# A change to a kernel

A Trainium2 kernel in raw Bass. Each change is traced through the code before it is run; then its result is given, and at the end why.

## The inputs

From the reference program:

~~~python
D_MODEL = 2048
BATCH = 1
SEQ = 512
DEPTH = 2
DEC_BATCH = 8
DEC_SEQ = 1
PAST_LEN = 2048
PAGE_SIZE = 128
N_EVEN = (DEPTH + 1) // 2
N_ODD = DEPTH // 2
BRANCH = D_MODEL // 2
HA = 4
DVA = BRANCH // HA
DKA = DVA // 2
GLA_RANK = 16
GLA_TAU = 16.0
GLA_CHUNK = 64
HB = 4
DVB = BRANCH // HB
DKB = DVB // 2
RET_CHUNK = 128
ROPE_BASE = 10000.0
HC = 8
DC = BRANCH // HC
SB_BLOCK = 128
SB_OFFSET_NEAR = 4.0
SB_OFFSET_FAR = 10.0
DG = 8
DGC = BRANCH // DG
D_CHUNK = 128
RMS_EPS = 1e-6
EVEN_SIZES = (HA * DKA, HA * DKA, HA * DVA, GLA_RANK, HA * DVA, HB * DKB, HB * DKB, HB * DVB, HB * DVB)
ODD_SIZES = (HC * DC, HC * DC, HC * DC, HC * DC, BRANCH, BRANCH, BRANCH)
W_EVEN = HA * DVA + HB * DVB
W_ODD = HC * DC + BRANCH
kernel_name = 'hybrid_gla_retnet_stickbreak_chunkmlp_step'
~~~

The reference program's inputs, by name, type and shape:

~~~text
x_prompt: float32 [1, 512, 2048]
x_sample: float32 [8, 1, 2048]
state_gla: float32 [1, 8, 4, 128, 256]
state_ret: float32 [1, 8, 4, 128, 256]
cache_k: float32 [1, 160, 128, 8, 128]
cache_v: float32 [1, 160, 128, 8, 128]
page_table: int32 [8, 16]
c_prompt: float32 [1, 2048]
c_sample: float32 [8, 2048]
e_norm_g: float32 [1, 2048]
e_w_ada: float32 [1, 2048, 6144]
e_b_ada: float32 [1, 6144]
e_w_in: float32 [1, 2048, 6160]
e_w_a2: float32 [1, 16, 512]
e_b_a: float32 [1, 512]
e_gla_norm_g: float32 [1, 1024]
e_ret_norm_g: float32 [1, 1024]
e_w_out: float32 [1, 2048, 2048]
o_norm_g: float32 [1, 2048]
o_w_ada: float32 [1, 2048, 6144]
o_b_ada: float32 [1, 6144]
o_w_in: float32 [1, 2048, 7168]
o_q_norm_g: float32 [1, 128]
o_k_norm_g: float32 [1, 128]
o_sb_offset: float32 [1, 8]
o_v_norm_g: float32 [1, 1024]
o_w_s: float32 [1, 8, 128, 128]
o_b_s: float32 [1, 8, 128]
o_w_out: float32 [1, 2048, 2048]
~~~

## The kernel

This version passes the check below. Parts that the changes do not touch are left out, as marked.

~~~python
from contextlib import ExitStack
import numpy as np
import concourse.bass as bass
from concourse import mybir
F32 = mybir.dt.float32
F32R = mybir.dt.float32r
I32 = mybir.dt.int32
ALU = mybir.AluOpType
ACT = mybir.ActivationFunctionType
P = 128
D = 2048
KC = D // P
# ... lines 13 to 22 left out
HC = 8
# ... lines 24 to 55 left out
def constants():
# ... lines 57 to 66 left out
        m, last = to_mid[:, n * CH], upto[:, n * CH + CH - 1]
# ... lines 68 to 74 left out
    pick = np.zeros((P, HC))
    for q in range(4):
        for e in range(2):
            pick[32 * q + 2 * q + e, 4 * e + q] = 1.0
    c["pick"] = pick
# ... lines 80 to 89 left out
    m, last = CH // 2, CH
# ... lines 91 to 97 left out
CHIP = ("ident", "cum_mid", "cum_small", "chunk_mask", "below", "from_key", "upto_t", "swap", "pick", "fold9")
def build(nc, a, o, cst):
    ctx = ExitStack()
    with ctx:
# ... lines 102 to 104 left out
        def s(name):
            if name not in sems:
                sems[name] = ctx.enter_context(nc.semaphore(name))
            return sems[name]
# ... lines 109 to 123 left out
        per_head = sb("per_head", [P, 3, HC])
# ... lines 125 to 145 left out
        S = region(2 * 256).rearrange("p (n d) -> p n d", n=2)
# ... lines 147 to 186 left out
        OS = region(64).rearrange("p (h b) -> p h b", h=HC)
        GS = region(64).rearrange("p (h b) -> p h b", h=HC)
# ... lines 189 to 191 left out
        orow = z[:, 0:256]
# ... lines 193 to 199 left out
        m012 = ctx.enter_context(nc.psum_tensor("m012", [P, 1536], F32))
        m3 = ctx.enter_context(nc.psum_tensor("m3", [P, 512], F32))
        M = [m012[:, 512 * n:512 * n + 512] for n in range(3)] + [m3[:, :]]
# ... lines 203 to 432 left out
        def _(pe):
            def mm(out, lhsT, rhs, start=True, stop=True):
                return pe.matmul(out, lhsT, rhs, start=start, stop=stop, skip_group_check=True)
# ... lines 436 to 443 left out
            def tile_unit(name, i, u, hh, par, stage, mix=None, turn_=None, part=(0, 8), half=None):
                b = unit_ready(name, i, u)
                turn_ = hh if turn_ is None else turn_
                for k in range(*part):
# ... lines 448 to 451 left out
                    for w, x in ((hi, act_hi), (hi, act_lo), (lo, act_hi)):
                        for h in range(2):
                            last = mm(pt[par][:, h, 0:HALF], w, x[:, c, HALF * h:HALF * h + HALF],
# ... lines 455 to 462 left out
            def mod_unit(name, i, u, k0, bank):
                sl, loaded = unit(name, i, u)
                pe.wait_ge(s(f"raw{sl}"), loaded)
                for k in range(2):
                    c = k0 + k
                    q = 32 * (c % 4)
                    last = mm(bank[q:q + 9, :], cond[:, c, :], raw[:, sl, 512 * k:512 * k + 512],
                              start=(c < 4), stop=(c >= 12))
                last.then_inc(s("pe_mod"), 1)
            def mod_fold(g, bank):
                pe.wait_ge(s("mod_row"), g + 1)
                for j in range(4):
                    last = mm(bank[:, 9 * j:9 * j + 9], mrow[:, P * j:P * j + P], cm["fold9"][:, :])
# ... lines 476 to 518 left out
            def feature_sum(src, big, small_, done):
                mm(big, ones[:, :], src[:, 0:T])
                mm(small_, ones[:, :], src[:, T:N]).then_inc(s(done), 1)
# ... lines 522 to 541 left out
            def decay_gates():
# ... lines 543 to 545 left out
                for t in range(3):
                    last = mm(M[t], ra_rows[:, P * t:P * t + P], wa2)
# ... lines 548 to 550 left out
                mm(M[0], ra_rows[:, 3 * P:4 * P], wa2)
                for h in range(HEADS):
                    last = mm(M[1][:, 8 * h:8 * h + 8], wa2[:, P * h:P * h + P], ra_rows[:, T:N])
                last.then_inc(s("la_x"), 1)
                yield
            def first0(i, gla):
# ... lines 557 to 572 left out
                if gla:
                    pe.wait_ge(s("lah"), i + 1)
                    for t in range(NT):
                        mm(M[0][:, P * t:P * t + P], lah[:, t, :], cm["cum_mid"][:, :])
                        last = mm(M[1][:, 6 * t:6 * t + 6], lah[:, t, :], cm["cum_small"][:, :])
                    last.then_inc(s("cum"), 1)
                else:
                    mm(M[0], cm["swap"][:, :], G[2][:, 0:T])
                    mm(M[1], cm["swap"][:, :], G[3][:, 0:T])
                    mm(M[2][:, 0:8], cm["swap"][:, :], G[2][:, T:N])
                    mm(M[2][:, 8:16], cm["swap"][:, :], G[3][:, T:N]).then_inc(s("swapped"), 1)
# ... lines 584 to 589 left out
                for t in range(NT):
                    last = mm(M[2][:, P * t:P * t + P], G[3][:, P * t:P * t + P], G[2][:, P * t:P * t + P])
# ... lines 592 to 595 left out
            def key_values(i, half):
# ... lines 597 to 599 left out
                    pe.wait_ge(s("ktok"), i + 1)
                for n in range(4 * half, 4 * half + 4):
                    r = CH * (n % 2)
                    last = mm(M[n % 2][:, 128 * (n % 4 - n % 2):128 * (n % 4 - n % 2) + 256],
                              ktok[r:r + CH, n // 2, :], vtok[r:r + CH, n // 2, :])
                last.then_inc(s("kv"), 1)
            def rest0(i):
                key_values(i, 1)
                yield
                pe.wait_ge(s("st_step"), i * 8 + 8)
                pe.wait_ge(s("sct"), i + 1)
                for e in range(2):
                    for q in range(4):
                        last = mm(M[2][32 * q:32 * q + 32, 256 * e:256 * e + 256], q32, st[:, 2 * q + e, :])
                last.then_inc(s("os"), 1)
                pe.wait_ge(s("s_step"), i * 8 + 8)
                pe.wait_ge(s("carry"), i * 7 + 7)
                for t in range(NT):
                    mm(M[t // 2][:, 256 * (t % 2):256 * (t % 2) + 256], sct[:, t, :], vtok[:, t, :],
                       start=(t % 2 == 0), stop=False)
                for n in range(1, NCH):
                    r, t = CH * (n % 2), n // 2
                    last = mm(M[t // 2][r:r + CH, 256 * (t % 2):256 * (t % 2) + 256], G[2][:, CH * n:CH * n + CH],
                              carry[:, n, :], start=False)
                last.then_inc(s("o"), 1)
                yield
                yield
                yield
                pe.wait_ge(s("o_n"), i + 1)
                for d in range(2):
                    for t in range(NT):
                        tr(M[d][:, P * t:P * t + P], rows[:, t, P * d:P * d + P])
                    for e in range(2):
                        last = mm(M[2][:, 8 * d + 4 * e:8 * d + 4 * e + 4], rows[:, 4 + e, P * d:P * d + P],
                                  cm["pick"][:, 4 * e:4 * e + 4])
                last.then_inc(s("o_t"), 1)
                yield
                yield
            def l0(i, mix, fine=()):
                walk("l0", i, L0_ORDER, i * 6 + T_L0, 1, group=i * 2 + 8, mix=mix, fine=fine)
                finish(mix)
            l0(0, passed(decay_gates(), first0(0, True)))
            with pe.Fori(1, HEADS) as i:
                l0(i, passed(rest0(i - 1), first0(i, True)))
            l0(HEADS, passed(rest0(HEADS - 1), first0(HEADS, False)))
            with pe.Fori(HEADS + 1, 2 * HEADS - 1) as i:
                l0(i, passed(rest0(i - 1), first0(i, False)))
            rest = rest0(2 * HEADS - 1)
            l0(2 * HEADS - 1, last_passed(rest0(2 * HEADS - 2), first0(2 * HEADS - 1, False), rest), FINE)
            for u, part in ((0, (0, 4)), (0, (4, 8)), (1, (0, 4)), (1, (4, 8)),
                            (2, (0, 6)), (3, (0, 6)), (2, (6, 8)), (3, (6, 8))):
                t, hh = OUT_FIRST[u]
                if hh == 0 and part[0] == 0:
                    pe.wait_ge(s("evac"), T_OUT0 + t - 1)
                tile_unit("out0", 0, u, hh, (T_OUT0 + t) % 2, 1 if t == 0 else None, part=part)
                if u == 0:
                    go_on(rest)
                if u == 1 and part[0] == 0:
                    finish(rest)
            with pe.Fori(1, 8) as j:
                walk("out0", j, OUT_ORDER, j * 2 + T_OUT0, T_OUT0 % 2)
            pe.wait_ge(s("x_sq"), 2)
            feature_sum(tmp[4], M[0], M[1][:, 0:8], "x_ss")
            def l1a_mix():
                for n in range(L1A_STEPS):
                    for r in range(4):
                        if n == Q_SUM[r]:
                            pe.wait_ge(s("q_sq"), r + 1)
                            for t in range(2):
                                mm(M[t], ones[:, :], tmp[t][:, 0:T])
                                last = mm(M[2][:, 8 * t:8 * t + 8], ones[:, :], tmp[t][:, T:N])
                            last.then_inc(s("q_ss"), 1)
                    if n == Q_SUM[3] + 2:
                        pe.wait_ge(s("q_col"), 1)
                        tr(M[1][0:64, 0:P], qcol).then_inc(s("q_t"), 1)
                    yield
            mix = l1a_mix()
            for j in range(4):
                walk("l1a", j, L1A_ORDER, j * 4 + T_L1A, T_L1A % 2, stage=2 if j == 0 else None, mix=mix)
            finish(mix)
# ... lines 680 to 686 stand in the diff
                if k == 0:
                    pe.wait_ge(s("s_weight"), i + 1)
                for p in (2 * k, 2 * k + 1):
                    slot = value_slot(p)
                    pe.wait_ge(s(f"page{slot}"), value_loads(i, p) * 16)
                    for q in range(4):
                        last = mm(M[3][32 * q:32 * q + NB, 0:256], wv[:, 8 * p:8 * p + 8],
                                  pages[:, slot, 256 * q:256 * q + 256], start=(p == 0), stop=(p == NPAGE - 1))
                    last.then_inc(s("v_free"), 1)
# ... lines 696 to 708 stand in the diff
                    feature_sum(tmp[4], M[0], M[1][:, 0:8], "vd_ss")
                value_pages(i, 0)
                yield
                pe.wait_ge(s("k_sq"), i + 1)
                if first:
                    pe.wait_ge(s("rv"), 1)
                else:
                    pe.wait_ge(s("gated"), i)
# ... lines 717 to 724 stand in the diff
                pe.wait_ge(s("evac"), i * 5 + (T_L1B + 2))
                pe.wait_ge(s("kn"), i + 1)
                for t in range(NT):
                    tr(M[0][:, P * t:P * t + P], G[0][:, P * t:P * t + P])
                    tr(M[1][:, P * t:P * t + P], G[1][:, P * t:P * t + P])
                    last = tr(M[2][:, P * t:P * t + P], tmp[2][:, P * t:P * t + P])
                last.then_inc(s("p1"), 1)
                value_pages(i, 2)
                yield
                pe.wait_ge(s("tok_a"), i + 1)
                pe.wait_ge(s("tok_v"), i + 1)
                for b in range(NT):
                    mm(m012[:, SB_OFF[b]:SB_OFF[b] + T - P * b], G[0][:, P * b:P * b + P], tmp[1][:, P * b:T])
                tr(M[2][0:NB, 256:256 + P], G[0][:, T:N])
                tr(M[2][0:NB, 384:384 + P], G[1][:, T:N]).then_inc(s("z"), 1)
                value_pages(i, 3)
                yield
                value_pages(i, 4)
                yield
                value_pages(i, 5)
                pe.wait_ge(s("rest"), i + 1)
                for b in range(NT):
                    off = SB_OFF[b]
                    last = mm(m012[:, off:off + T - P * b], cm["from_key"][:, :], za[:, off:off + T - P * b],
                              start=True, stop=(b == 3))
                    for l in range(b + 1, NT):
                        last = mm(m012[:, off + P * (l - b):off + T - P * b], ones[:, :],
                                  za[:, SB_OFF[l]:SB_OFF[l] + T - P * l], start=False, stop=(l == 3))
                last.then_inc(s("between"), 1)
                yield
                value_pages(i, 6)
                yield
                value_pages(i, 7)
                pe.wait_ge(s("weight"), i + 1)
                for b in range(NT):
                    mm(M[0][:, P * b:T], vtok1[:, b, :], za[:, SB_OFF[b]:SB_OFF[b] + T - P * b],
                       start=(b == 0), stop=(b == 3))
                for t in range(NT):
                    mm(M[1][:, P * t:P * t + P], vntok[:, t, :], wst, start=True, stop=False)
                    last = mm(M[1][:, P * t:P * t + P], ones[0:1, :], brow[0:1, 0:P], start=False, stop=True)
                last.then_inc(s("oc"), 1)
                yield
            def l1b(i, odd):
                mix = mix1(i)
                walk("l1b", i, L1B_ORDER, i * 5 + T_L1B, (T_L1B + odd) % 2, mix=mix)
                finish(mix)
            l1b(0, 0)
            with pe.Fori(0, 3) as n:
                l1b(n * 2 + 1, 1)
                l1b(n * 2 + 2, 0)
            l1b(7, 1)
            def last_pick():
                pick(8)
                yield
            def transposed(j, t):
                pe.wait_ge(s("evac"), j * 2 + (T_OUT1 + t + 1))
                if not (isinstance(j, int) and j == 0):
                    pe.wait_ge(s("yo"), j * 2 + (t - 1))
                    pe.wait_ge(s("ys"), j * 2 + (t - 1))
                y = G[2 + t]
                for q in range(NT):
                    tr(M[t][:, P * q:P * q + P], y[:, P * q:P * q + P])
                tr(M[2 + t][0:NB, 0:P], y[:, T:N]).then_inc(s("y1_t"), 1)
            def turn(j, first):
                yield
                if not first:
                    transposed(j - 1, 1)
                yield
                yield
                transposed(j, 0)
                yield
            mix = turn(0, True)
            go_on(mix)
            for u, (t, hh) in enumerate(OUT1_FIRST):
                if u % 2 == 0:
                    pe.wait_ge(s("evac"), T_OUT1 + t - 1)
                tile_unit("out1", 0, u, hh, (1 + t) % 2, 3 if t == 0 else None, last_pick() if u == 0 else None, u % 2)
                go_on(mix)
            walk("out1", 1, OUT_ORDER, T_OUT1 + 2, 1, mix=turn(1, False))
            with pe.Fori(2, 8) as j:
# ... lines 805 to 807 left out
        def _(act):
# ... lines 809 to 1102 left out
            act.wait_ge(s("g1_clamp"), HC)
            sigmoid(pair_c).then_inc(s("g1_sig"), 1)
            act.wait_ge(s("pe_tile"), tile_no("out1", 0, 0))
            for c in TAKE1:
                if c == TAKE1[0]:
                    act.wait_ge(s("gated"), HC - 1)
                if c == KC - 1:
                    act.wait_ge(s("gated"), HC)
# ... lines 1111 to 1113 left out
            act.wait_ge(s("kv_out"), 64 * HC)
# ... lines 1115 to 1137 left out
        def _(dve):
# ... lines 1139 to 1461 left out
            dve.wait_ge(s("act_ready"), 32)
            evac_first(0, 2)
            lo("out0", 0, 4)
            evac_first(1, 3)
            lo("out0", 0, 5)
            add_squares(0, 0, True)
            step.straight()
            with dve.Fori(1, 8) as j:
                step.body(j, 1, 4)
                out0(j)
            step.end(7, 4)
            add_squares(7, 1, last=True)
            for part in range(4):
                norm(1, part)
            dve.wait_ge(s("act_ready"), 48)
            dve.wait_ge(s("x1_out"), 16)
            step(dve.memset(tmp[4], 0.0))
            step.straight()
            def gelu_arg(y, x):
                step(ts_(y, y, 0.044715, 1.0, ALU.mult, ALU.add))
                step(stt(y, y, GELU, x, ALU.mult, ALU.mult))
                return ts_(y, y, -40.0, None, ALU.max)
            def key_page(b, p, to):
                if p == 0:
                    dve.wait_ge(s("qb"), b * 16 + 16)
                slot = key_slot(p)
                dve.wait_ge(s(f"page{slot}"), b * 128 + 16 * (p // 2 + 1))
                for h in range(HC):
                    kpage = pages[:, slot, P * h:P * h + P]
                    last = dve.tensor_tensor_reduce(kpage, kpage, qb[:, P * h:P * h + P], 1.0, 0.0,
                                                    ALU.mult, ALU.add, to[:, 8 * p + h:8 * p + h + 1])
                last.then_inc(s("k_free"), 1)
            def key_pages(b, k, to):
                for p in (2 * k, 2 * k + 1):
                    key_page(b, p, to)
            def pair(r):
                return g23 if r % 2 else g01
            def value_gate(r, k):
                g = pair(r)
                if k == 0:
                    dve.wait_ge(s("vd_x2"), r + 1)
                    gelu_arg(pair_b, g).then_inc(s("vd_u"), 1)
                if k == 1:
                    dve.wait_ge(s("vd_sig"), r + 1)
                    tt(g, g, pair_b, ALU.mult).then_inc(s("vd_g"), 1)
                    dve.wait_ge(s("vd_g"), r + 1)
                    step(copy(wide[:, 2 * r + 8:2 * r + 10, :].rearrange("p c n -> p (c n)"), g))
                if k == 3:
                    dve.wait_ge(s("vd_g2"), r + 1)
                    step(tt(tmp[4], tmp[4], tmp[2], ALU.add))
                    tt(tmp[4], tmp[4], tmp[3], ALU.add).then_inc(s("vd_sq"), 1)
                    dve.wait_ge(s("vd_sq"), r + 1)
            def l1a_mix():
                for n in range(L1A_STEPS):
                    for r in range(4):
                        if n == Q_SUM[r] + 1:
                            dve.wait_ge(s("q_rs"), r + 1)
                            for t in range(2):
                                last = stt(wide[:, 2 * r + t, :], G[r % 2 * 2 + t], cols[:, C_QN:C_QN + 1], tmp[t],
                                           ALU.mult, ALU.mult)
                            step(last)
                        value_gate(r, n - V_AT[r])
                    if n == Q_SUM[3] + 1:
                        copy(qcol.rearrange("p (b h) -> p h b", b=NB), wide[:, 0:HC, T:N]).then_inc(s("q_col"), 1)
                    for p in range(NPAGE):
                        if n == KEYS0_AT[p]:
                            key_page(0, p, zs[0])
                    yield
            mix = l1a_mix()
            for j in range(4):
                walk("l1a", j, L1A_ORDER, lambda k, x: copy(halves(G[L1A_TO[k]]), x), T_L1A % 2, mix=mix)
            finish(mix)
            step.straight()
            def masks(x):
                for off in (0, 512, 896, 1024):
                    last = tt(x[:, off:off + P], x[:, off:off + P], cm["below"][:, :], ALU.mult)
                return last
            def rows_kept(n):
                dve.wait_ge(s("v_free"), n * 16)
                copy(orow, M[3][:, 0:256]).then_inc(s("orow"), 1)
# ... lines 1542 to 1548 stand in the diff
                tt(G[2], G[2], tmp[3], ALU.mult)
                step(tt(G[3], G[3], tmp[4], ALU.mult))
                step(tt(G[4], G[4], G[3], ALU.mult))
                step(ts_(tmp[2][:, T:N], tmp[2][:, T:N], per_head[:, 1, bass.ds(hd, 1)],
                         per_head[:, 2, bass.ds(hd, 1)], ALU.mult, ALU.add))
                to = wide[:, bass.ds(hd + 8, 1), :].rearrange("p c n -> p (c n)")
                copy(GS[:, bass.ds(hd, 1), :].rearrange("p c n -> p (c n)"), G[2][:, T:N])
                tt(to[:, T:N], G[4][:, T:N], tmp[2][:, T:N], ALU.mult)
                dve.wait_ge(s("oc"), n)
                tt(to[:, 0:T], G[4][:, 0:T], M[1], ALU.mult)
                tt(wide[:, bass.ds(hd, 1), 0:T].rearrange("p c n -> p (c n)"), G[2][:, 0:T], M[0], ALU.mult)\
                    .then_inc(s("gated"), 1)
            def mix1(i, odd, last=False):
                first = isinstance(i, int) and i == 0
                zi, zn = zs[odd], zs[1 - odd]
                def keys(at):
                    if at in KEYS_AT and not last:
                        key_pages(i + 1, KEYS_AT.index(at), zn)
                def v_normed():
                    stt(tmp[2], wide[:, bass.ds(i + 8, 1), :].rearrange("p c n -> p (c n)"),
                        cols[:, bass.ds(i + C_VN, 1)], G[5], ALU.mult, ALU.mult).then_inc(s("vn"), 1)
                zv = zi.rearrange("p (g h) -> p g h", h=HC)
                dve.wait_ge(s("k_free"), i * 16 + 16)
                step(stt(zv, zv, SCALE, per_head[:, 0:1, :].to_broadcast([P, NPAGE, HC]), ALU.mult, ALU.add))
                stt(zsa, zi, -1.0, zi, ALU.mult, ALU.max).then_inc(s("zs_abs"), 1)
                if first:
                    value_gate(3, 1)
# ... lines 1576 to 1583 stand in the diff
                tt(later[:, 0:112], zsa[:, 8:120], zsa[:, 16:128], ALU.add)
                step(copy(later[:, 112:120], zsa[:, 120:128]))
                for d in (2, 4):
                    step(tt(later[:, 0:120 - 8 * d], later[:, 0:120 - 8 * d], later[:, 8 * d:120], ALU.add))
                tt(later[:, 0:56], later[:, 0:56], later[:, 64:120], ALU.add).then_inc(s("s_later"), 1)
                keys(1)
                yield
                dve.wait_ge(s("s_sum"), i + 1)
                tt(zi, zi, M[3][:, 256:384], ALU.subtract).then_inc(s("s_lw"), 1)
                if first:
                    value_gate(3, 3)
                else:
                    gate(i)
# ... lines 1597 to 1602 stand in the diff
                yield
                if first:
                    dve.wait_ge(s("rv"), 1)
                    v_normed()
                else:
                    dve.wait_ge(s("kv_out"), i * 64)
                    dve.wait_ge(s("cv_out"), i * 16)
                dve.wait_ge(s("p0"), i + 1)
                tt(wst, M[2][:, 0:P], cm["upto_t"][:, :], ALU.mult)
                copy(srow[0:NB, 2 * P:3 * P], M[2][0:NB, P:2 * P])
                dve.wait_ge(s("k_rs"), i + 1)
                stt(G[0], G[0], cols[:, C_KN:C_KN + 1], tmp[0], ALU.mult, ALU.mult).then_inc(s("kn"), 1)
                keys(4)
                yield
                dve.wait_ge(s("p1"), i + 1)
                copy(vntok, M[2].rearrange("p (t d) -> p t d", t=NT)).then_inc(s("tok_v"), 1)
                keys(5)
                yield
                dve.wait_ge(s("z"), i + 1)
                step(ts_(z, m012[:, 0:SB_ALL], SCALE, per_head[:, 0, bass.ds(i, 1)], ALU.mult, ALU.add))
                step(masks(z))
# ... lines 1624 to 1633 stand in the diff
                gelu_arg(tmp[0], G[4]).then_inc(s("u_u"), 1)
                yield
                dve.wait_ge(s("between"), i + 1)
                tt(z, z, m012[:, 0:SB_ALL], ALU.subtract).then_inc(s("lw"), 1)
                keys(9)
                dve.wait_ge(s("w_e"), i + 1)
                masks(za).then_inc(s("weight"), 1)
                yield
                dve.wait_ge(s("u_sig"), i + 1)
                tt(G[4], G[4], tmp[0], ALU.mult)
                dve.wait_ge(s("evac"), i * 5 + (T_L1B + 5))
                ts_(tmp[3], G[2], -40.0, None, ALU.max)
                ts_(tmp[4], G[3], -40.0, None, ALU.max).then_inc(s("g1_clamp"), 1)
                keys(10)
                yield
            def l1b(i, odd, last=False):
                mix = mix1(i, odd, last)
                walk("l1b", i, L1B_ORDER, None, mix=mix)
                finish(mix)
            l1b(0, 0)
            step.straight()
            with dve.Fori(0, 3) as n:
                step.body(n, 0, 24)
                l1b(n * 2 + 1, 1)
                l1b(n * 2 + 2, 0)
            step.end(3, 24)
            l1b(7, 1, True)
            rows_kept(8)
            dve.wait_ge(s("pe_tile"), tile_no("out1", 0, 0))
            for n, c in enumerate(TAKE1):
                if n == 4:
                    gate(HC)
                if c == 0:
                    rows_picked(8)
                    dve.wait_ge(s("mixed1"), HC)
                    tt(wide[:, 0:HC, T:N], OS, GS, ALU.mult).then_inc(s("mixed1_all"), 1)
                take(3, c, n)
            step.straight()
            def row(j, t):
                dve.wait_ge(s("y1_t"), j * 2 + (t + 1))
                copy(yrow[:, bass.ds(j * 256 + P * t, P)], M[2 + t][0:NB, 0:P]).then_inc(s("ys"), 1)
            def rows_out(j, first):
                yield
                if not first:
                    row(j - 1, 1)
                yield
                yield
                row(j, 0)
                yield
            def out1(j, first=False, ahead=(0, 1)):
                def evac(k, x):
                    dve.wait_ge(s("evac"), j * 2 + (T_OUT1 + k))
                    if not first:
                        dve.wait_ge(s("y1_t"), j * 2 + (k - 1))
                    return residual(1, x, j, k, G[2 + k])
                mix = rows_out(j, first)
                walk("out1", j, OUT_ORDER, evac, 1, mix=mix, ahead=ahead)
            dve.wait_ge(s("act_ready"), 64)
            out1(0, True)
            step.straight()
            with dve.Fori(1, 7) as j:
                step.body(j, 1, 4)
                out1(j)
            step.end(6, 4)
            out1(7, ahead=())
            row(7, 1)
        def layer1_pages(pool):
            pool.wait_ge(s("ptab"), 16)
            pool.wait_ge(s("st_out"), 128)
            pool.wait_ge(s("s_out"), 128)
            ck = a["cache_k"][0].rearrange("n s h d -> n s (h d)")
            def key_page(b, p):
                first = isinstance(b, int) and b == 0
                page = pool.value_load(ptab[0:1, bass.ds(b * NPAGE + p, 1)], min_val=0, max_val=NPOOL - 1)
                if p >= 2 or not first:
                    pool.wait_ge(s("k_free"), b * 16 + (p - 1))
                    pool.sem_inc(s("pool_waited"), 1)
                pool.dma_start(pages[:, key_slot(p), :], ck[bass.ds(page, 1)].rearrange("n s d -> (n s) d"))\
                    .then_inc(s(f"page{key_slot(p)}"), 16)
            def queries(b):
# ... lines 1714 to 1734 left out
            head_weights(HC - 1)
# ... lines 1736 to 1836 left out
_OUTS = [("y_prompt", (1, T, D)), ("y_sample", (NB, 1, D)),
         ("gla_prompt", (1, 1, HEADS, P, 256)), ("gla_sample", (1, NB, HEADS, P, 256)),
         ("ret_prompt", (1, 1, HEADS, P, 256)), ("ret_sample", (1, NB, HEADS, P, 256)),
         ("k_prompt", (1, 1, T, HC, P)), ("v_prompt", (1, 1, T, HC, P)),
         ("k_sample", (1, NB, 1, HC, P)), ("v_sample", (1, NB, 1, HC, P)), ("chunk_v", (1, NB, 1, BR))]
# ... lines 1842 to 1861 left out
~~~

## The check

Each version is built for the chip and then run in the instruction-level simulator with its race detector on. The run must end, and the outputs must be finite and agree with the reference within bounds. A version can fail by a data race, a semaphore race, a deadlock, NaN or inf, wrong values, a read of memory that it has not written, or a refusal by the build. The simulator fills memory that was never written with NaN and refuses most reads of bytes that still belong to an earlier tile.

## Change 1, to the kernel above

~~~diff
--- before.py
+++ after.py
@@ -680,7 +680,7 @@
             def pick(n):
                 pe.wait_ge(s("orow"), n)
                 for e in range(2):
-                    last = mm(M[3][:, 384 + 4 * e:388 + 4 * e], orow[:, P * e:P * e + P],
+                    last = mm(M[2][:, 384 + 4 * e:388 + 4 * e], orow[:, P * e:P * e + P],
                               cm["pick"][:, 4 * e:4 * e + 4])
                 last.then_inc(s("picked"), 1)
             def value_pages(i, k):
@@ -696,13 +696,13 @@
             def mix1(i):
                 first = isinstance(i, int) and i == 0
                 yield
-                if not first:
-                    pick(i)
                 yield
                 pe.wait_ge(s("s_rest"), i + 1)
                 mm(M[3][:, 256:384], cm["from_key"][:, :], zsa, start=True, stop=False)
                 pe.wait_ge(s("s_later"), i + 1)
                 mm(M[3][:, 256:376], ones[:, :], later, start=False, stop=True).then_inc(s("s_sum"), 1)
+                if not first:
+                    pick(i)
                 yield
                 if first:
                     pe.wait_ge(s("vd_sq"), 4)
@@ -717,8 +717,8 @@
                 pe.wait_ge(s("ws_in"), i * 32 + 32)
                 mm(M[0], ones[:, :], tmp[0][:, 0:T])
                 mm(M[1][:, 0:8], ones[:, :], tmp[0][:, T:N])
+                pe.wait_ge(s("vn"), i + 1)
                 tr(M[2][:, 0:P], ws)
-                pe.wait_ge(s("vn"), i + 1)
                 tr(M[2][0:NB, P:2 * P], tmp[2][:, T:N]).then_inc(s("p0"), 1)
                 value_pages(i, 1)
                 yield
@@ -1542,7 +1542,7 @@
             def rows_picked(n):
                 dve.wait_ge(s("picked"), n)
                 copy(OS[:, :, bass.ds(n - 1, 1)].rearrange("p (q e) b -> p e (q b)", e=2),
-                     M[3][:, 384:384 + HC].rearrange("p (e q) -> p e q", e=2)).then_inc(s("mixed1"), 1)
+                     M[2][:, 384:384 + HC].rearrange("p (e q) -> p e q", e=2)).then_inc(s("mixed1"), 1)
             def gate(n):
                 hd = n - 1
                 dve.wait_ge(s("g1_sig"), n)
@@ -1576,8 +1576,6 @@
                 else:
                     rows_kept(i)
                 yield
-                if not first:
-                    rows_picked(i)
                 dve.wait_ge(s("zs_l"), i + 1)
                 stt(zsa, zi, 0.0, zsa, ALU.max, ALU.add).then_inc(s("s_rest"), 1)
                 dve.wait_ge(s("s_rest"), i + 1)
@@ -1597,6 +1595,7 @@
                 yield
                 copy(tmp[1], wide[:, bass.ds(i, 1), :].rearrange("p c n -> p (c n)"))
                 if not first:
+                    rows_picked(i)
                     dve.wait_ge(s("gated"), i)
                     v_normed()
                 keys(3)
@@ -1624,10 +1623,10 @@
                 stt(za, z, -1.0, z, ALU.mult, ALU.max).then_inc(s("z_abs"), 1)
                 copy(srow[0:NB, 0:2 * P], M[2][0:NB, 256:512]).then_inc(s("srow"), 1)
                 yield
-                keys(7)
                 dve.wait_ge(s("z_l"), i + 1)
                 step(stt(za, z, 0.0, za, ALU.max, ALU.add))
                 masks(za).then_inc(s("rest"), 1)
+                keys(7)
                 yield
                 keys(8)
                 dve.wait_ge(s("u_x2"), i + 1)
~~~

### Trace

1. The hunks in order.
- PE `pick(n)` targets `M[2][:, 384:392]` instead of `M[3]`.
- PE `mix1` issues `pick(i)` after the `s_sum` matmuls.
- PE waits for `vn` before `tr(M[2][:, 0:P], ws)`, not after it.
- DVE `rows_picked` reads `M[2][:, 384:392]`.
- `rows_picked(i)` leaves the section before `zs_l`.
- It enters the section before the `gated` wait and `v_normed()`.
- `keys(7)` moves after `masks(za)` with its `rest` increment.

2. Who uses bank M[2] before the new write? In head i-1 it holds `m012[:, 1024:1280]`, from `z` and `between`, plus transposes at 256:512. DVE reads these in `ts_(z, m012[:, 0:SB_ALL], ...)`, in `srow` and in `tt(z, z, m012..., subtract)` for `lw`. The `oc` matmuls use M[0] and M[1]. `rows_kept(i)` increments `orow` later on the DVE queue, which the Trainium skill's PSUM page calls strict FIFO. For i=1, `pick` waits `orow` >= 1, after these DVE reads of head 0; for i=7 the value is 7. The write is ordered after them.

3. Can another engine access M[2] while pick writes? DVE, released by `s_sum`, reads `M[3][:, 256:384]`, and `gate(i)` reads M[0] and M[1]. These are other banks. The PSUM page makes collisions a matter of bank and quadrant, so they are clear. The printed lines give ACT no M[2] use in this section.

4. Who overwrites the result? DVE now runs `wait picked`, `copy(OS..., M[2]...)`, `wait gated`, `v_normed()` with `vn`. PE after pick writes M[3] in `value_pages(i, 0)`, then M[0] and `M[1][:, 0:8]`, then waits `vn` >= i+1 before either M[2] transpose. With i=1, `vn`=2 follows `rows_picked(1)` on DVE. In the old position the `ws` transpose could have met that read in M[2]; the moved wait covers it.

5. Does the moved `vn` wait close a cycle? For i >= 1, `v_normed` needs `picked` i and `gated` i. Pick is earlier on PE; gate needs `g1_sig` and the previous `oc`, also earlier. For i=0, DVE waits `rv`, whose PE source `vd_ss` precedes this section. DVE waits for `p0` only after `v_normed`. No cycle.

6. Does pick's late place deadlock? PE waits `s_rest` and `s_later`; DVE gives both before waiting for `s_sum`, with no `picked` wait ahead now. `rows_picked` comes one section later. It closes.

7. Flags: each pick matmul uses start=True, clearing M[2] bits only. No accumulation group is open there at this point. In M[3], `from_key` starts 256:384 and `later` adds to 256:376; pick no longer stands in that bank. `value_pages` starts afresh at p=0, after `s_weight`, which follows the DVE `s_lw` read. The starting M[3] write is protected from `rows_kept` by `s_rest`, later on DVE.

8. Is `orow` still intact when pick reads it? It is `z[:, 0:256]`, and lives longer now. The next printed write of z is after `wait z` i+1, and PE issues `z` long after pick; matmuls complete in program order. `later` is now written before pick reads. ACT work released by `s_lw` may also overlap pick. The placements of `later` and the ACT outputs are left out, so no overlap can be shown.

9. Last row: `last_pick` waits `orow` 8, after all DVE reads of M[2] in head 7. DVE reads it in `rows_picked(8)` before `out1`. PE's first `M[2][0:NB, 0:P]` transpose is `transposed(0, 0)`, waiting `evac` T_OUT1+1. DVE's `evac` callback waits T_OUT1 for k=0 and returns `residual`, consistent with DVE making that increment, after `rows_picked(8)`. The helper itself is left out. The transpose also reads G[2], the result of that residual.

10. Counts: `picked` and `mixed1` still get one increment each for heads 1 to 8; the final `mixed1` wait remains HC=8. OS columns n-1 run 0 to 7, all written before the product. No `step` call is added or removed, so `step.body(n, 0, 24)` still fits. The operand is a PE output to fp32 PSUM read by DVE, with 8 columns inside 512.

11. `keys(7)`: is the page data or z_l order disturbed? It reads its page and `qb`, writes the page and `zn`, and increments `k_free` in the same key order before `keys(8)`. `rest` now comes earlier, after the same `masks(za)`. The `z_l` wait depends on `z_abs`, already issued. No result of `keys(7)` is needed for it.

12. The riskiest access is DVE's read of `M[2][:, 384:392]` against `tr(M[2][:, 0:P], ws)`; `pe.wait_ge(s("vn"), i + 1)`, now ahead of the transpose, closes it. The remaining uncertainty is the unprinted layout around `orow`. A pass is forecast.

Verdict before the run: it passes the check (chance of passing: 83 in 100).

### Result

The version passed the check. It also gave the right result on a Trainium2 chip.

## Why change 1 passed

A near version failed with a data race:

~~~text
PsumBankConflict: PSUM bank conflict (core 0): PE WRITE(m012) and the earlier DVE READ(m012) both use PSUM bank 6, partitions 0-31, and nothing orders them: the earlier instruction is DVE instruction #1594 and engine PE is only synchronized with DVE instructions through #1591.
Prior Instruction I-16069 : DVE TensorCopy out=[dt.float32@arena_set:R[DVE_tmp_16074][[16600, 128], [8, 2], [16, 4]]] in=[dt.float32@m012_set+1408:[[1536, 128], [1, 8]]]  update:S[mixed1]++1
[cut]
~~~

From that version to this one:

~~~diff
--- before.py
+++ after.py
@@ -718,6 +718,6 @@
                 mm(M[0], ones[:, :], tmp[0][:, 0:T])
                 mm(M[1][:, 0:8], ones[:, :], tmp[0][:, T:N])
+                pe.wait_ge(s("vn"), i + 1)
                 tr(M[2][:, 0:P], ws)
-                pe.wait_ge(s("vn"), i + 1)
                 tr(M[2][0:NB, P:2 * P], tmp[2][:, T:N]).then_inc(s("p0"), 1)
                 value_pages(i, 1)
~~~

The easiest place to break is bank M[2]. `pick` now writes `M[2][:, 384:392]`, DVE copies it in `rows_picked`, and PE soon transposes `ws` into `M[2][:, 0:P]`. The columns are disjoint but the bank is the same. The Trainium skill's PSUM page sets the rule: two engines must be kept apart by bank and quadrant, not by address.

DVE issues the `OS` copy from M[2], then `v_normed()`, which increments `vn`. PE now has `pe.wait_ge(s("vn"), i + 1)` ahead of `tr(M[2][:, 0:P], ws)`. DVE is strict FIFO by the same page, so for i >= 1 that value follows the copy. The other PE waits before it (`k_sq`, `gated` at i, `ws_in`) do not visibly cover the copy; `gated` reaches i in `gate(i)`, which precedes `rows_picked(i)`.

The near version differs only in having the wait after the `ws` transpose. Its message names the DVE TensorCopy at `m012_set+1408`, which is 1024 + 384, updating `mixed1`: the `rows_picked` copy. PE was synchronized only through DVE #1591, before #1594. The PE write's details are cut, but the `ws` transpose is the only PE write whose order against the `vn` wait differs between the two versions, so it is the partner; the `M[0]` and `M[1]` matmuls beside it use other banks.

The trace in hindsight. The forecast was right. Step 4 decided it: it names the M[2] read, the `ws` transpose and the moved `vn` wait, and the near version's message confirms that pair's DVE side. Step 5 leaned on the unprinted producer of `rv`, step 7 on the unprinted path from `s_lw` to `s_weight`, step 8 on the unprinted placement of `later` and the ACT outputs, and step 9 on the unprinted `residual`. The simulator pass settles these doubts for the check. The chip run separately shows a right result, though not that each ordering was exercised.

To carry over. When a small result moves into a PSUM bank that another engine's work soon reuses, check that a wait covering its last reader stands before the first write to any columns of that bank and quadrant, not just before a later one.
